# A change to a kernel

A Trainium2 kernel in raw Bass. Each change is traced through the code before it is run; then its result is given, and at the end why.

## The inputs

From the reference program:

~~~python
D_MODEL = 1024
BATCH = 1
SEQ = 1024
DEPTH = 1
D_MIX = D_MODEL
POOL_WIDTH = D_MIX // 4
POOL_WINDOWS = (2, 4, 8, 16)
N_POOL_GROUPS = len(POOL_WINDOWS)
POOL_GROUP_DIM = POOL_WIDTH // N_POOL_GROUPS
SSD_WIDTH = D_MIX - POOL_WIDTH
SSD_HEAD_DIM = 64
SSD_HEADS = SSD_WIDTH // SSD_HEAD_DIM
SSD_GROUPS = 4
SSD_HEADS_PER_GROUP = SSD_HEADS // SSD_GROUPS
SSD_STATE = 128
SSD_CONV = 4
SSD_CHUNK = 128
SSD_CONV_DIM = SSD_WIDTH + 2 * SSD_GROUPS * SSD_STATE
IN_PROJ_DIM = POOL_WIDTH + SSD_WIDTH + SSD_CONV_DIM + SSD_HEADS
N_EXPERT_GROUPS = 4
EXPERTS_PER_GROUP = 8
N_EXPERTS = N_EXPERT_GROUPS * EXPERTS_PER_GROUP
TOP_K = 2
EXPERT_FF = 512
MOE_BLOCK = 128
NORM_EPS = 1e-6
N_MIXERS = 4
HEAD_DIM = 64
N_Q_HEADS = D_MODEL // HEAD_DIM
N_KV_HEADS = 4
GQA_GROUP = N_Q_HEADS // N_KV_HEADS
ATTN_Q_DIM = N_Q_HEADS * HEAD_DIM
ATTN_KV_DIM = N_KV_HEADS * HEAD_DIM
ATTN_IN_DIM = ATTN_Q_DIM + 2 * ATTN_KV_DIM
SWA_WINDOW = 128
SWA_BLOCK = 128
MOBA_BLOCK = 256
def setup_inputs(seed=0):
    out = dict(first_inputs(seed))
    for name, value in second_inputs(seed + 1).items():
        if name != "x":
            out[name + "_2"] = value
    return out
def setup_inputs(seed=0):
    import zlib
    import numpy as np
    out = dict(_drawn_inputs(seed))
    spreads = {}
    factors = {'b_group': 6.06,
     'b_router': 4.984,
     'norm_mix_2': 5.799,
     'norm_ffn_2': 4.076,
     'swa_sinks_2': 31.464}
    for name, (base, spread) in spreads.items():
        noise = np.random.default_rng([zlib.crc32(name.encode()), seed]).standard_normal(out[name].shape)
        drawn = base * np.exp(spread * noise) if base else spread * noise
        out[name] = __import__('jax').numpy.asarray(drawn.astype(out[name].dtype))
    for name, factor in factors.items():
        out[name] = (out[name] * factor).astype(out[name].dtype)
    return out
~~~

## The kernel

This version passes the check below. Parts that the changes do not touch are left out, as marked.

~~~python
from contextlib import ExitStack, contextmanager
import concourse.bass as bass
from concourse import mybir
import numpy as np
ALU = mybir.AluOpType
ACT = mybir.ActivationFunctionType
AX = mybir.AxisListType
F32 = mybir.dt.float32
F32R = mybir.dt.float32r
I32 = mybir.dt.int32
P = 128
T = 1024
D = 1024
KT = D // P
NT = T // P
HALF = 512
POOL_T, SSD_T, CONV_T = 2, 6, 14
CONV = 4
HEADS, HD, GROUPS, STATE = 12, 64, 4, 128
HPG = HEADS // GROUPS
CH = 128
NCH = T // CH
EG, EPG = 4, 8
NE = EG * EPG
# ... lines 25 to 29 left out
UT = KT + FF // P
NPAIR, RING = UT // 2, 17
# ... lines 32 to 34 left out
FF_PARTS = (8, 8, 6)
# ... lines 36 to 38 left out
MOD_FIRST = 6
# ... lines 40 to 58 left out
class Lane:
    def __init__(self, stage, key):
        self.stage, self.key = stage, key
        self.sem = stage.sem("n_" + key)
        self.count, self.i, self.per, self.base, self.loops = CREDIT, None, 0, 0, 0
    def start(self, eng):
        self.e = eng
        eng.sem_inc(self.sem, CREDIT)
# ... lines 67 to 69 left out
    def __call__(self, ins, name=None):
        ins.then_inc(self.sem, 1)
# ... lines 72 to 75 left out
    def settle(self):
        self.e.wait_ge(self.sem, self.at())
# ... lines 78 to 91 left out
class Stage:
# ... lines 93 to 103 left out
    def sb(self, name, shape, dt=F32):
        return self.ctx.enter_context(self.nc.sbuf_tensor(f"{self.name}_{name}", shape, dt))
    def ps(self, name, shape, dt=F32):
        return self.ctx.enter_context(self.nc.psum_tensor(f"{self.name}_{name}", shape, dt))
    def sem(self, name):
        self.sems.append(self.ctx.enter_context(self.nc.semaphore(f"{self.name}_{name}")))
        return self.sems[-1]
    def block(self):
        return self.nc.Block()
    def wait(self, eng, lane, name, i=None):
        count, per, trips = self.counts.get((self.name, lane.key, name), (CREDIT + 1, 0, 0))
        if trips and i is None:
            i = trips - 1
        eng.wait_ge(lane.sem, count + per * i if trips and per else count)
class Steps:
    def __init__(self, st, lead, owner):
        self.lead, self.owner = lead, owner
        self.sem = {n: st.sem("s_" + n) for names in owner.values() for n in names}
    def start(self, e, eng):
        for n in self.owner[eng]:
            e.sem_inc(self.sem[n], self.lead)
    def done(self, ins, name):
        ins.then_inc(self.sem[name], 1)
    def skip(self, e, name):
        e.sem_inc(self.sem[name], 1)
    def wait(self, e, name, step):
        e.wait_ge(self.sem[name], step + (self.lead + 1))
class Gemm:
    def __init__(self, st, kt=KT, psum=True):
        self.st = st
        self.raw = st.sb("w_raw", [P, 2, kt * P])
# ... lines 135 to 138 left out
        self.s_loaded = [st.sem(f"w_loaded{b}") for b in range(2)]
        self.s_first, self.s_hi, self.s_split, self.s_mult, self.s_emptied = (
            st.sem(n) for n in ("w_first_hi", "w_hi", "w_split", "w_mult", "w_emptied"))
    def banks(self):
        self.acc = [self.st.ps(f"acc{b}", [P, T]) for b in range(2)]
    def load(self, sp, i, base, b, src, kt=KT):
        sp.wait_ge(self.s_split, 2 * i + (base + b + 1))
        sp.dma_start(self.raw[:, b, 0:kt * P], src).then_inc(self.s_loaded[b], 16)
    def split(self, pool, i, base, b, kt=KT):
        raw, hi, lo = (x[:, b, 0:kt * P] for x in (self.raw, self.hi, self.lo))
# ... lines 149 to 151 left out
        pool.tensor_copy(hi, raw).then_inc(self.s_hi, 1)
        pool.wait_ge(self.s_hi, 2 * i + (base + b + 1))
        pool.tensor_tensor(lo, raw, hi.bitcast(F32), ALU.subtract).then_inc(self.s_split, 1)
    def first(self, sp=None, by=None, srcs=()):
        for b in range(2):
            if sp:
                sp.dma_start(self.raw[:, b, :], srcs[b]).then_inc(self.s_loaded[b], 16)
            if by:
                if b == 0:
                    by.sem_inc(self.s_split, 2)
                by.wait_ge(self.s_loaded[b], 16)
                by.nop(nofuse=True)
                by.tensor_copy(self.hi[:, b, :], self.raw[:, b, :]).then_inc(self.s_first, 1)
                by.wait_ge(self.s_first, b + 1)
                by.tensor_tensor(self.lo[:, b, :], self.raw[:, b, :], self.hi[:, b, :].bitcast(F32), ALU.subtract).then_inc(self.s_split, 1)
    def after_first(self, pool):
        pool.wait_ge(self.s_split, 4)
        pool.sem_inc(self.s_hi, 2)
    def mult(self, pe, i, base, b, xh, xl, kt=KT, hs=(0, HALF), before=None, to=None):
# ... lines 171 to 189 left out
class Kernel:
# ... lines 191 to 197 left out
    def build(self, upto=None):
        nc = self.nc
        with ExitStack() as ctx:
            sb = lambda n, s, d=F32: ctx.enter_context(nc.sbuf_tensor(n, s, d))
# ... lines 202 to 204 left out
            self.x = sb("x_res", [P, KT, T])
# ... lines 206 to 209 left out
            self.acs_dram = nc.dram_tensor("acs_scratch", (NCH, HEADS, CH), F32).ap()
            self.h_dram = nc.dram_tensor("h_scratch", (T, D), F32).ap()
# ... lines 212 to 217 left out
            with self.stage("moew") as self.weights:
                self.raw = self.weights.sb("raw", [P, RING, 2 * D])
                self.xg, self.idx = self.weights.sb("xg", [P, D]), self.weights.sb("idx", [P, 1], I32)
                self.s_w = [self.weights.sem(f"w{p}") for p in range(UT // 2)]
                self.s_idx, self.s_g = self.weights.sem("idx"), self.weights.sem("gathered")
# ... lines 223 to 237 left out
    def rstd(self, st, sq_sum, total, rstd, name="rstd", after=None):
# ... lines 239 to 248 left out
        def act(e):
            st.wait(e, st.dve, name + "_inv")
            st.act(e.activation(rstd[:, :], rstd[:, :], ACT.Sqrt), name)
# ... lines 252 to 273 left out
        def act(e):
            if shift is not None:
                st.wait(e, st.dve, "mod")
            for k in range(KT):
                st.wait(e, st.dve, f"scaled{k}")
                if shift is None:
                    st.act(e.activation(self.xh[:, k, :], tmp[:, k % 4, :], ACT.Copy), f"hi{k}")
                else:
                    st.act(e.activation(self.xh[:, k, :], tmp[:, k % 4, :], ACT.Identity, bias=shift[:, k:k + 1]), f"hi{k}")
# ... lines 283 to 286 left out
    def sum_squares(self, st, sq, acc, ready, each=lambda e, k: None):
        def act(e):
            ready(e)
            for k in range(KT):
                if k >= 2:
                    st.wait(e, st.dve, f"sq_added{k - 2}")
                each(e, k)
                st.act(e.activation(sq[:, k % 2, :], self.x[:, k, :], ACT.Square), f"sq{k}")
# ... lines 295 to 303 left out
    def modulation(self, st, wa, silu_c, s_wa, first, trips, per=3):
        s_ada = st.sem("ada")
# ... lines 306 to 323 left out
    def mixer_in(self):
# ... lines 325 to 327 left out
        PAD, NB, WA = 16, 4, 5
# ... lines 329 to 333 left out
        with self.stage("in") as st:
            g = Gemm(st)
            raw = st.sb("raw", [P, 2, PAD + T])
# ... lines 337 to 342 left out
            s_wp, s_c, s_acs = st.sem("wp"), st.sem("c"), st.sem("acs")
            s_wa = [st.sem(f"wa{b}") for b in range(4)]
            turn = st.ps("turn", [P, 2 * HALF])
# ... lines 346 to 349 left out
            sums, root, ada_bias = st.sb("sums", [P, NT]), st.sb("root", [P, NT]), st.sb("bias", [P, 3 * MOD_FIRST])
            s_cols, s_first_ada = st.sem("cols"), st.sem("first_ada")
            s_x, s_first_wa = [st.sem(f"x{t}") for t in range(NT)], [st.sem(f"first_wa{n}") for n in range(WA)]
            halves = [slice(h * HALF, (h + 1) * HALF) for h in range(2)]
            ada_load, ada_dve, ada_finish, s_ada = self.modulation(st, wa, turn, s_wa, 3 * MOD_FIRST, CONV_T // 2, 4)
            mixes = st.ps("mix", [P, 2 * HALF])
            mix = [mixes[:, h] for h in halves]
            turned = {("raw", t): (turn, mixes)[(t + t // NB) % 2] for t in range(NT)}
# ... lines 358 to 363 left out
            with st.block() as blk:
                @blk.sync
                def _(e):
# ... lines 367 to 372 left out
                    def weights(b):
                        e.dma_start(g.raw[:, b, :], W[b]).then_inc(g.s_loaded[b], 16)
# ... lines 375 to 393 left out
                    st.wait(e, st.act, f"raw{NT - 1}")
# ... lines 395 to 420 left out
                def _(e):
                    st.pe.start(e)
                    e.sem_inc(g.s_mult, 2)
# ... lines 424 to 435 left out
                    def product(b, h, k):
                        for t, (w, v) in enumerate(((g.hi, self.xh), (g.hi, self.xl), (g.lo, self.xh))):
                            m = e.matmul(g.acc[b][:, halves[h]], w[:, b, k * P:(k + 1) * P], v[:, k, halves[h]],
                                         start=(k == 0 and t == 0), stop=(k == KT - 1 and t == 2))
                        return m
# ... lines 441 to 495 left out
                def _(e):
# ... lines 497 to 506 left out
                    def raw_out(t):
                        st.wait(e, st.pe, f"raw{t}")
# ... lines 509 to 516 left out
                    def high(n):
                        h, k = FIRST[n]
                        st.wait(e, st.dve, f"scaled{h}{k}")
                        st.act(e.activation(self.xh[:, k, halves[h]], tmp[n % 4], ACT.Identity, bias=self.mod[:, k:k + 1]), f"hi{h}{k}")
# ... lines 521 to 578 left out
                    for j in range(POOL_T):
                        gate(1 + j)
                        for h in range(2):
# ... lines 582 to 584 left out
                            st.act(e.activation(wrk[:, j, h * HALF:(h + 1) * HALF], mix[h][:, :], ACT.Copy,
                                                scale=self.col("pool_scale", j)), f"pool_out{j}{h}")
# ... lines 587 to 594 left out
                def _(e):
                    st.dve.start(e)
                    e.sem_inc(g.s_emptied, 2)
                    e.sem_inc(s_ada, 4)
# ... lines 599 to 615 left out
                    def diagonal(q):
                        st.wait(e, st.act, f"root{q}")
# ... lines 618 to 629 left out
                    def low(n):
                        h, k = FIRST[n]
                        st.wait(e, st.act, f"hi{h}{k}")
                        st.dve(e.scalar_tensor_tensor(self.xl[:, k, halves[h]], tmp[n % 4], self.mod[:, k:k + 1],
                                                      self.xh[:, k, halves[h]].bitcast(F32), ALU.add, ALU.subtract), f"lo{h}{k}")
# ... lines 635 to 744 left out
    def ssd(self):
# ... lines 746 to 749 left out
        with self.stage("ssd") as st:
# ... lines 751 to 762 left out
            s_fill, s_zeros, s_state0, s_skip = (st.sem(n) for n in ("fill", "zeros", "state0", "skip"))
            s_row = [st.sem(f"row{b}") for b in range(3)]
# ... lines 765 to 779 left out
            with st.block() as blk:
                @blk.sync
                def _(e):
                    for c in range(NCH):
                        row = self.acs_dram[c].rearrange("h t -> (h t)").unsqueeze(0).to_broadcast([P, HEADS * CH])
                        if c >= 3:
                            wait(e, "y", c - 3)
                        e.dma_start(ce[c % 3], row).then_inc(s_row[c % 3], 16)
# ... lines 788 to 863 left out
                def _(e):
                    steps.start(e, "act")
                    e.preload_act_table(ACT.Exp)
                    def exps(c):
                        b, row = c % 2, ce[c % 3]
# ... lines 869 to 946 left out
    def mixer_out(self):
        x, acc, ins = self.x, self.acc_sq, self.ins
        xbc, zs, Q = self.xbc, self.zs, T // 4
        R = EG + NE
        with self.stage("mixout") as st:
# ... lines 952 to 961 left out
            s_x, s_wr = st.sem("x"), st.sem("wr")
# ... lines 963 to 965 left out
            with st.block() as blk:
                @blk.sync
                def _(e):
                    for b in range(2):
                        e.sem_inc(g.s_loaded[b], 16)
# ... lines 971 to 976 left out
                def _(e):
# ... lines 978 to 981 left out
                    scale, shift = self.mod[:, 32:40], self.mod[:, 24:32]
                    st.pool(e.tensor_tensor(self.w_route[:, :, :], wr[:, :, :], scale.unsqueeze(2).to_broadcast([P, KT, R]), ALU.mult))
# ... lines 984 to 990 left out
                def _(e):
                    st.pe.start(e)
                    e.sem_inc(g.s_mult, 2)
# ... lines 994 to 1009 left out
                    def product(b, h, k):
                        for t, (w, xs) in enumerate(((g.hi, self.xh), (g.hi, self.xl), (g.lo, self.xh))):
                            m = e.matmul(g.acc[b][:, halves[h]], w[:, b, k * P:(k + 1) * P], xs[:, k, halves[h]],
                                         start=(k == 0 and t == 0), stop=(k == KT - 1 and t == 2))
                        return m
                    def first_products():
                        e.wait_ge(g.s_split, 4)
                        e.wait_ge(g.s_emptied, 2)
                        for n in range(len(first) + LAG):
                            if n < len(first):
# ... lines 1020 to 1024 left out
                                m = product(0, h, k)
                                if n == len(first) - 1:
                                    m.then_inc(g.s_mult, 1)
                            if n >= LAG:
                                m = product(1, *first[n - LAG])
# ... lines 1030 to 1048 left out
                def _(e):
                    st.act.start(e)
                    e.wait_ge(self.s_w_first, 32)
                    for b in range(2):
                        e.activation(g.hi[:, b, :], self.w_first[:, b, :], ACT.Copy).then_inc(g.s_first, 1)
# ... lines 1054 to 1057 left out
                    for h, j in steps:
                        st.wait(e, st.dve, f"normed{h}{j}")
                        st.act(e.activation(self.xh[:, POOL_T + j, halves[h]], y(h, j), ACT.Copy), f"hi{h}{j}")
# ... lines 1061 to 1067 left out
                def _(e):
                    st.dve.start(e)
                    e.sem_inc(g.s_emptied, 2)
                    e.sem_inc(g.s_split, 2)
                    def split(b):
                        e.wait_ge(g.s_first, b + 1)
                        e.tensor_tensor(g.lo[:, b, :], self.w_first[:, b, :], g.hi[:, b, :].bitcast(F32), ALU.subtract).then_inc(g.s_split, 1)
# ... lines 1075 to 1080 left out
                    def low(h, j):
                        st.wait(e, st.act, f"hi{h}{j}")
                        st.dve(e.tensor_tensor(self.xl[:, POOL_T + j, halves[h]], y(h, j), self.xh[:, POOL_T + j, halves[h]].bitcast(F32), ALU.subtract), f"lo{h}{j}")
                    for n, (h, j) in enumerate(steps):
# ... lines 1085 to 1087 left out
                        if n:
                            low(*steps[n - 1])
                    low(*steps[-1])
# ... lines 1091 to 1104 left out
    def tables(self, sb):
# ... lines 1106 to 1108 left out
        self.end_of = sb("end_of", [P, NE], I32)
        self.groups = sb("groups", [P, 1], I32)
        self.rows = sb("rows", [P, NGRP + 2], I32)
        self.w_route, self.b_route = sb("w_route", [P, KT, EG + NE]), sb("b_route", [P, EG + NE])
        self.lg = self.w_route[:, :, :].rearrange("p k r -> p (k r)")
    def route(self):
# ... lines 1115 to 1127 stand in the diff
                if name not in W:
                    W[name] = st.sb(name, [P, n])
                a = W[name][:, 0:n]
                if len(shape) == 2:
                    return a.rearrange("p (a b) -> p a b", b=shape[1])
                if len(shape) == 3:
                    return a.rearrange("p (a b c) -> p a b c", b=shape[1], c=shape[2])
                return a
            both, one_g = buf("both", NT * NE), buf("one_g", 2 * NT, NB)
            g_exp, e_exp = buf("g_exp", NT, EG), buf("e_exp", NT)
            expert = buf("expert", 1)
            lg = self.lg.rearrange("p (t r) -> p t r", r=R)
            with st.block() as blk:
                @blk.sync
                def _(e):
                    e.dma_start(self.late[:, :], ins["consts"][:, NEARLY:NCONST]).then_inc(s_late, 16)
                    for n in range(2 * NPAIR):
                        o, p = n // NPAIR, n % NPAIR
# ... lines 1146 to 1151 stand in the diff
                    st.pe.start(e)
                    for t in range(NT):
                        m = e.matmul(small[:, t:t + 1], self.acc_sq[:, t * P:(t + 1) * P], self.const("ones")[:, 0:1], start=True, stop=True)
                    st.pe(m, "sums")
                    def turn(t):
                        if t >= 2:
                            st.wait(e, st.act, f"htok{t - 2}")
# ... lines 1159 to 1171 stand in the diff
                            st.wait(e, st.dve, f"one_p{n // NT}")
                        m = e.matmul(small[:, NT:NT + NB], one_p[:, n, :], one_g[:, n, :], start=(n == 0), stop=(n == 2 * NT - 1))
                    st.pe(m, "rows")
                    st.wait(e, st.dve, "expert")
                    m = e.matmul(small[0:1, P:2 * P], expert, self.const("ident"), start=True, stop=True)
                    st.pe(m, "expert_row")
                @blk.scalar
# ... lines 1179 to 1195 stand in the diff
                    st.act(e.activation(e_exp, e_exp, ACT.Exp), "e_exp")
                @blk.gpsimd
                def _(e):
# ... lines 1199 to 1206 stand in the diff
                @blk.vector
                def _(e):
                    dve = st.dve
                    dve.start(e)
                    def do(ins, name=None):
                        dve(ins, name)
                        dve.settle()
# ... lines 1214 to 1216 left out
                    def first_largest(v, n, onehot, most):
                        eq, low = buf(f"eq{n}", NT, n), buf("low", NT)
                        do(e.tensor_reduce(most, v, AX.X, ALU.max))
                        do(e.tensor_tensor(eq, v, over(most.unsqueeze(2), NT, n), ALU.is_equal))
# ... lines 1221 to 1226 stand in the diff
                    do(e.reciprocal(root[:, :], root[:, :]), "inv")
                    st.wait(e, st.act, "root")
                    do(e.tensor_tensor(lg, lg, over(root[:, :].unsqueeze(2), NT, R), ALU.mult))
                    do(e.tensor_tensor(lg, lg, over(self.b_route[:, :].unsqueeze(1), NT, R), ALU.add))
                    g_one, g_most = buf("g_one", NT, EG), buf("g_most", NT)
                    first_largest(lg[:, :, 0:EG], EG, g_one, g_most)
                    do(e.tensor_tensor(g_exp, lg[:, :, 0:EG], over(g_most.unsqueeze(2), NT, EG), ALU.subtract), "g_arg")
                    el = lg[:, :, EG:].rearrange("p t (g x) -> p t g x", g=EG)
                    prod, within = buf("prod", NT, EG, EPG), buf("within", NT, EPG)
# ... lines 1236 to 1238 left out
                    one, most = [buf(f"one{k}", NT, EPG) for k in range(2)], [buf(f"most{k}", NT) for k in range(2)]
# ... lines 1240 to 1242 left out
                    do(e.tensor_tensor(e_exp, most[1], most[0], ALU.subtract), "e_arg")
                    hot = [buf(f"hot{k}", NT, EG, EPG) for k in range(2)]
                    for k in range(2):
                        do(e.tensor_tensor(hot[k], over(one[k].unsqueeze(2), NT, EG, EPG), g_wide, ALU.mult))
                    flat = [buf(f"hot{k}", NT * NE) for k in range(2)]
                    do(e.tensor_tensor(both, flat[0], flat[1], ALU.add), "chosen")
                    st.wait(e, st.pe, "ranked")
                    rank, tot = buf("rank", NT, NE), one_p[:, NT:NT + 2, :].rearrange("p a b -> p (a b)").rearrange("p (t x) -> p t x", x=NE)
                    upto, cnt = buf("prod", NT, NE), buf("cnt", NE)
                    do(e.tensor_copy(tot, ranks[:, NT * NE:2 * NT * NE].rearrange("p (t x) -> p t x", x=NE)))
                    do(e.memset(upto[:, 0, :], 0.0))
                    for t in range(1, NT):
# ... lines 1255 to 1271 stand in the diff
                    for k in range(2):
                        do(e.tensor_tensor(flat[k], flat[k], buf("rank", NT * NE), ALU.mult))
                        do(e.tensor_reduce(slot[:, k * NT:(k + 1) * NT], buf(f"hot{k}", NT, NE), AX.X, ALU.add))
                    in_block, blocks = buf("in_block", 2 * NT), buf("blocks", 2 * NT)
# ... lines 1276 to 1283 left out
                    ended = buf("ended", NE)
                    do(e.tensor_scalar(ended, end, self.const("tokid")[:, 0:1], None, ALU.is_le))
                    do(e.tensor_reduce(expert, ended, AX.X, ALU.add))
                    do(e.tensor_scalar(expert, expert, float(NE - 1), None, ALU.min), "expert")
                    do(e.tensor_copy(self.slots[:, :], slot))
                    do(e.tensor_copy(self.end_of[:, :], end))
                    begun, ng = buf("begun", NGRP), buf("ng", 1)
                    do(e.tensor_tensor(begun, over(end[:, NE - 1:NE], NGRP), self.const("group_steps"), ALU.is_gt))
# ... lines 1292 to 1297 left out
                    psum_, den = buf("g_sum", NT), buf("den", NT)
# ... lines 1299 to 1305 left out
    def expert_pair(self, x, p):
        src, at = (self.ins["w13"], 2 * P * p) if p < KT // 2 else (self.ins["w2"], 2 * P * (p - KT // 2))
        return src[x, at:at + 2 * P, :].rearrange("(a p) d -> p a d", p=P)
    def experts(self):
        raw, s_w = self.raw, self.s_w
# ... lines 1311 to 1314 left out
        with self.stage("moe") as st:
            wup, wdown = self.x, st.sb("wdown", [P, FF // P, D])
# ... lines 1317 to 1322 left out
            xturn, aturn = st.ps("xturn", [P, D]), st.ps("aturn", [P, HALF])
            s_copied = [st.sem(f"copied{p}") for p in range(NPAIR)]
            s_upfree, s_downfree = st.sem("up_free"), st.sem("down_free")
            s_silu, s_act, s_aturn, s_at, s_yout = (st.sem(n) for n in ("silu", "act", "aturn", "at", "yout"))
            s_sent = [st.sem(f"sent{b}") for b in range(CT)]
            s_xturn = st.sem("xturn")
            s_xt = {k: st.sem("xt_" + k) for k in ("act", "dve")}
            ngroups = lambda e: e.value_load(self.groups[0:1, 0:1], min_val=0, max_val=NGRP - 1)
            expert = lambda e, v: e.value_load(self.expert_of[0:1, bass.ds(v, 1)], min_val=0, max_val=NE - 1)
            place = lambda o, p: (NPAIR * o + p) % RING
            landed = lambda o, t, n: raw[:, bass.ds(place(o, t // 2), 1), D * (t % 2):D * (t % 2 + n)].rearrange("p a d -> p (a d)")
            flat = lambda w, t, n: w[:, t:t + n, :].rearrange("p t d -> p (t d)")
            rows = lambda j: slice(TOK * j, TOK * (j + 1))
            def copy_up(e, k, v, pieces, o, then=lambda: None):
                for n_, (t, n) in enumerate(pieces):
                    e.wait_ge(s_w[t // 2], 16 * o + 16)
# ... lines 1339 to 1341 left out
                    m = e.activation(to, src, ACT.Copy) if k == "act" else e.tensor_copy(to, src)
# ... lines 1343 to 1345 left out
            def copy_down(e, k, v, o):
                t, n = DOWN[k]
                e.wait_ge(s_w[t // 2], 16 * o + 16)
# ... lines 1349 to 1351 left out
                m = e.activation(to, src, ACT.Copy) if k == "act" else e.tensor_copy(to, src)
                m.then_inc(s_copied[t // 2], n)
            def copy_x(e, k, g):
                e.wait_ge(s_xturn, g + 1)
                scale, shift = self.mod[:, 32:40], self.mod[:, 24:32]
                half = range(KT // 2) if k == "act" else range(KT // 2, KT)
                for j in half:
                    to, src = xt[:, j, :], xturn[:, j * P:(j + 1) * P]
                    if k == "dve":
                        m = e.tensor_scalar(to, src, scale[:, j:j + 1], shift[:, j:j + 1], ALU.mult, ALU.add)
                    else:
                        m = e.activation(to, src, ACT.Identity, bias=shift[:, j:j + 1], scale=scale[:, j:j + 1])
                m.then_inc(s_xt[k], 1)
            with st.block() as blk:
                @blk.sync
                def _(e):
                    def load(x, p, was, gone):
                        e.wait_ge(s_copied[was], 2 * gone)
                        e.nop(nofuse=True)
                        e.wait_ge(s_w[p], 16 * x)
                        at = place(x, p)
                        dst = raw[:, at, :] if isinstance(at, int) else raw[:, bass.ds(at, 1), :].rearrange("p o d -> p (o d)")
# ... lines 1374 to 1383 stand in the diff
                        for p in range(NPAIR - 1):
                            load(i + 3, p, p + 1, gone)
                        load(i + 3, NPAIR - 1, 0, ended(i + 1))
# ... lines 1387 to 1392 left out
                def _(e):
                    n = ngroups(e)
                    def gather(g):
# ... lines 1396 to 1399 left out
                        e.indirect_dma_start(out=xg[:, :], out_offset=None, in_=self.h_dram,
# ... lines 1401 to 1413 left out
                def _(e):
                    n = ngroups(e)
                    e.sem_inc(s_upfree, KT)
                    e.sem_inc(s_downfree, FF // P)
# ... lines 1418 to 1466 left out
                def _(e):
                    n = ngroups(e)
                    e.preload_act_table(ACT.Silu)
                    for b in range(CT):
                        e.sem_inc(s_sent[b], 16)
# ... lines 1472 to 1474 left out
                    def copy_a(v):
                        e.wait_ge(s_aturn, v + 1)
                        e.activation(at[:, :, :].rearrange("p c t -> p (c t)"), aturn[:, 0:FW], ACT.Copy).then_inc(s_at, 1)
# ... lines 1478 to 1517 left out
                def _(e):
                    n = ngroups(e)
                    e.sem_inc(s_yout, 2)
# ... lines 1521 to 1555 left out
    def middle(self):
# ... lines 1557 to 1559 left out
        HT = NT // 2
# ... lines 1561 to 1564 left out
        with self.stage("mid") as st:
            g = Gemm(st, psum=False)
            g.acc = [st.ps(f"acc{b}", [P, HALF]) for b in range(2)]
            later = [st.sb(f"y{k}", [P, 2, D]) for k in range(2)]
            ys = lambda k, n: self.qkv[:, QKV - 2 * HT + 2 * n + k, :] if n < HT else later[k][:, n % 2, :]
            rows = [self.acc_sq[:, :].rearrange("p (r t) -> p r t", r=2), st.sb("rows1", [P, 2, HALF])]
            weigh = st.sb("weigh", [P, KT, 2])
            small, root, fold = st.sb("small", [P, 2, 2 * HT]), st.sb("root", [P, 2, 2 * HT]), st.sb("fold", [P, KT])
            diag = st.sb("diag", [P, HT, P])
            turned = [st.ps(f"turned{b}", [P, D]) for b in range(2)]
            sums, spread = st.ps("sums", [P, HALF]), st.ps("spread", [P, HALF])
            s_g = [st.sem(f"g{n}") for n in range(NT)]
# ... lines 1577 to 1580 left out
            with st.block() as blk:
# ... lines 1582 to 1593 left out
                def _(e):
                    def gather(n):
                        if n >= HT + 2:
                            st.wait(e, st.pe, f"turned{n - 2}")
# ... lines 1598 to 1615 left out
                def _(e):
                    st.pe.start(e)
                    e.sem_inc(g.s_mult, 2)
                    def turn(n):
                        st.wait(e, st.dve, f"mixed{n}")
                        if n >= 2:
                            st.wait(e, st.dve, f"x{n - 2}")
                        for k in range(KT):
                            m = e.transpose(turned[n % 2][:, k * P:(k + 1) * P], ys(0, n)[:, k * P:(k + 1) * P], self.const("ident"))
                        st.pe(m, f"turned{n}")
                    def square_sums(n):
                        st.wait(e, st.act, f"sq{n}")
                        if n == 0:
                            st.wait(e, st.dve, "weigh")
                        for k in range(KT):
                            m = e.matmul(sums[:, 2 * n:2 * n + 2], sq[:, n % 2, k * P:(k + 1) * P], weigh[:, k, :], start=(k == 0), stop=(k == KT - 1))
                        st.pe(m, f"sums{n}")
                    def spread_rows(h, r):
                        st.wait(e, st.dve, f"diag{h}{r}")
                        if (h, r) != (0, 1):
                            st.wait(e, st.act, {(0, 0): "rows01", (1, 1): "rows00", (1, 0): "rows11"}[h, r])
                        for t in range(HT):
                            m = e.matmul(spread[:, t * P:(t + 1) * P], self.const("ones"), diag[:, t, :], start=True, stop=True)
# ... lines 1639 to 1656 stand in the diff
                    product(0, 3)
                    turn(7)
                    square_sums(6)
                    product(0, 4)
                    square_sums(7)
                    for j in range(5, 9):
                        product(0, j)
                    spread_rows(1, 1)
                    product(0, 9)
                    product(0, 10)
                    spread_rows(1, 0)
                    product(0, 11)
                    product(1, 0, lambda k: st.wait(e, st.dve, f"lo1{k}"))
                    for j in range(1, QKV):
                        product(1, j)
                @blk.scalar
                def _(e):
                    st.act.start(e)
                    e.preload_act_table(ACT.Sqrt)
                    def scale(n):
                        e.wait_ge(s_g[n], 32)
                        y = ys(0, n)
                        st.act(e.activation(y, y, ACT.Copy, scale=self.gates[:, n:n + 1]), f"scaled{n}")
                    def square(n):
                        st.wait(e, st.dve, f"x{n}")
                        if n >= 2:
                            st.wait(e, st.pe, f"sums{n - 2}")
                        st.act(e.activation(t3(sq[:, n % 2, :]), x[:, :, tokens(n)], ACT.Square), f"sq{n}")
                    def high(h, ks):
                        if h == 0 and 0 in ks:
                            st.wait(e, st.dve, "fold")
                        for k in ks:
                            st.act(e.activation(self.xh[:, k, half(h)], x[:, k, half(h)], ACT.Copy, scale=fold[:, k:k + 1]), f"hi{h}{k}")
                    def roots(h):
                        st.wait(e, st.dve, f"squares{h}")
                        st.act(e.activation(root[:, h, :], small[:, h, :], ACT.Sqrt), f"root{h}")
# ... lines 1693 to 1712 stand in the diff
                    square(7)
                    high(1, range(4))
                    roots(1)
                    high(1, range(4, KT))
                    row(1, 1)
                    row(1, 0)
                @blk.vector
                def _(e):
                    st.dve.start(e)
                    e.sem_inc(g.s_emptied, 2)
# ... lines 1723 to 1727 left out
                    def mix(n):
                        st.wait(e, st.act, f"scaled{n}")
                        y0, y1 = ys(0, n), ys(1, n)
                        st.dve(e.scalar_tensor_tensor(y0, y1, self.gates[:, n + NT:n + NT + 1], y0, ALU.mult, ALU.add), f"mixed{n}")
                    def add(n):
                        st.wait(e, st.pe, f"turned{n}")
                        for k in range(KT):
                            xn = x[:, k, tokens(n)]
                            st.dve(e.scalar_tensor_tensor(xn, turned[n % 2][:, k * P:(k + 1) * P], gate[:, k:k + 1], xn, ALU.mult, ALU.add), f"x{n}")
                    def low(h, ks):
                        for k in ks:
                            st.wait(e, st.act, f"hi{h}{k}")
                            st.dve(e.scalar_tensor_tensor(self.xl[:, k, half(h)], x[:, k, half(h)], fold[:, k:k + 1],
                                                          self.xh[:, k, half(h)].bitcast(F32), ALU.mult, ALU.subtract), f"lo{h}{k}")
                    def squares(h):
                        st.wait(e, st.pe, f"sums{HT * h + HT - 1}")
                        both = sums[:, 2 * HT * h:2 * HT * (h + 1)].rearrange("p (t r) -> p r t", r=2)
                        one, two = small[:, h, 0:HT], small[:, h, HT:]
                        st.dve(e.tensor_scalar(one, both[:, 0, :], 1.0 / D, EPS, ALU.mult, ALU.add))
# ... lines 1747 to 1749 left out
                        st.dve(e.scalar_tensor_tensor(two, both[:, 1, :], 1.0 / D, one, ALU.mult, ALU.mult))
# ... lines 1751 to 1756 left out
                    def diagonals(h, r):
                        st.wait(e, st.act, f"root{h}")
                        if (h, r) != (0, 1):
                            st.wait(e, st.pe, {(0, 0): "spread01", (1, 1): "spread00", (1, 0): "spread11"}[h, r])
                        for t in range(HT):
                            at = HT * r + t
                            st.dve(e.tensor_scalar(diag[:, t, :], self.const("ident"), root[:, h, at:at + 1], None, ALU.mult), f"diag{h}{r}")
# ... lines 1764 to 1773 left out
                        st.dve(e.scalar_tensor_tensor(xn, xn, self.col("final_norm_w", k), rows[h][:, 0, :], ALU.mult, ALU.mult))
                    mix(0)
                    e.wait_ge(self.s_spill, 16 * (KT + 1))
                    for n in range(HT):
# ... lines 1778 to 1794 stand in the diff
                    evict(0, 5)
                    low(1, range(4, KT))
                    evict(0, 6)
                    diagonals(1, 1)
                    for j in range(7, QKV):
                        evict(0, j)
                        if j == 9:
                            diagonals(1, 0)
# ... lines 1803 to 1809 left out
    def attention(self):
        qkv, QT, G4 = self.qkv, Q_HEADS * HD // P, Q_HEADS // KV_HEADS
        K0, V0, NU, NP = QT, QT + 2, NT * KV_HEADS // 2, 6
        with self.stage("att") as st:
# ... lines 1814 to 1822 left out
            tp, op = st.ps("turned", [P, 2 * HALF]), st.ps("o", [P, 2 * HALF])
            s_setup, s_vturned, s_vtok = (st.sem(n) for n in ("setup", "v_turned", "vtok"))
            owner = {"pe": ("scores", "turned", "pv"), "act": ("exp", "pt_prev", "pt_odd", "o_hi"),
# ... lines 1826 to 1839 left out
            with st.block() as blk:
                @blk.gpsimd
                def _(e):
                    start(e, "pool")
                    for u in range(NU):
                        for j, g in both(u):
                            wait(e, "rden", u)
                            wait(e, "turned", g - 2)
# ... lines 1848 to 1851 left out
                def _(e):
# ... lines 1853 to 1861 left out
                    def turns(u, i):
# ... lines 1863 to 1873 left out
                        done(m, "turned")
# ... lines 1875 to 1901 left out
                def _(e):
# ... lines 1903 to 1913 left out
                    def odd(u):
                        wait(e, "turned", both(u)[1][1])
                        wait(e, "pv", u - 1)
                        done(e.activation(pt[2][:, rest(u // 2)], tp[:, rest(u // 2)], ACT.Copy), "pt_odd")
                    def high(u):
                        wait(e, "pv", u)
                        x = slice(G4 * (u % 2), G4 * (u % 2) + G4)
                        done(e.activation(self.xh[:, x, cols(u // 2)], heads(op[:, u % 2 * HALF:u % 2 * HALF + HALF]), ACT.Copy), "o_hi")
                    for to, s in ((tp, 0), (op, 1)):
                        e.wait_ge(s_vturned, 2)
                        e.activation(vtok[:, NT // 2 * s:NT // 2 * (s + 1), :].rearrange("p t d -> p (t d)"), to[:, :], ACT.Copy).then_inc(s_vtok, 1)
                    exps(0, 0)
                    exps(0, 1)
                    for u in range(NU):
# ... lines 1928 to 1933 left out
                        else:
                            wait(e, "turned", both(u)[0][1])
                            wait(e, "pv", u - 2)
                            done(e.activation(pt[u % 2][:, 0:HALF], tp[:, 0:HALF], ACT.Copy), "pt_prev")
                        if u + 1 < NU:
                            exps(u + 1, 1)
                        if u:
                            high(u - 1)
                    odd(NU - 1)
                    high(NU - 1)
                @blk.vector
                def _(e):
# ... lines 1946 to 1949 left out
                    def score(u):
                        n = u // 2
                        wait(e, "scores", u)
                        for j, g in both(u):
                            wait(e, "turned", g - NP)
                            done(e.scalar_tensor_tensor(heads(p[:, g % NP, :])[:, :, keys(n)], heads(sc[j % 2][:, :])[:, :, keys(n)], HD ** -0.5,
                                                        bias[:, G4 * j:G4 * j + G4, keys(n)], ALU.mult, ALU.add), "scored")
                    def maximum(u):
# ... lines 1958 to 1963 left out
                        done(e.tensor_tensor(esink[:, pair(u), :], neg[:, pair(u), :], nsink[:, pair(u), :], ALU.subtract), "shift")
# ... lines 1965 to 1969 left out
                    def low(u):
                        wait(e, "o_hi", u)
                        x = slice(G4 * (u % 2), G4 * (u % 2) + G4)
                        done(e.tensor_tensor(self.xl[:, x, cols(u // 2)], heads(op[:, u % 2 * HALF:u % 2 * HALF + HALF]),
                                             self.xh[:, x, cols(u // 2)].bitcast(F32), ALU.subtract), "o_lo")
# ... lines 1975 to 1982 left out
                    for u in range(NU):
# ... lines 1984 to 1987 left out
                        wait(e, "turned", both(u)[0][1])
# ... lines 1989 to 1997 left out
    def tail(self):
        x, acc_sq, ins = self.x, self.acc_sq, self.ins
        ah, al = self.xh, self.xl
        HT, LASTW = NT // 2, FF_PARTS[-1]
        with self.stage("ff") as st:
# ... lines 2003 to 2008 left out
            turned = [total, st.ps("turned", [P, D])]
            s_o = [st.sem(f"o{b}") for b in range(2)]
# ... lines 2011 to 2022 left out
            with st.block() as blk:
                @blk.sync
                def _(e):
# ... lines 2026 to 2042 left out
                    for b in range(2):
                        e.wait_ge(s_o[b], 16 * HT)
# ... lines 2045 to 2058 left out
                def _(e):
                    st.pe.start(e)
                    e.sem_inc(g.s_mult, 2)
# ... lines 2062 to 2084 left out
                    def turn(t):
                        h, at = t // HT, P * t
                        st.wait(e, st.act, f"z{h}{KT - 1}")
                        if t >= 2:
                            st.wait(e, st.act, f"otok{t - 2}")
                        for k in range(KT):
                            m = e.transpose(turned[t % 2][:, k * P:(k + 1) * P], x[:, k, at:at + P], self.const("ident"))
                        st.pe(m, f"turned{t}")
# ... lines 2093 to 2105 left out
                def _(e):
# ... lines 2107 to 2125 left out
                    def out(t):
                        st.wait(e, st.pe, f"turned{t}")
# ... lines 2128 to 2132 left out
                    def root(h):
# ... lines 2134 to 2154 left out
                def _(e):
                    st.dve.start(e)
                    e.sem_inc(g.s_emptied, 2)
# ... lines 2158 to 2298 left out
~~~

## The check

Each version is built for the chip and then run in the instruction-level simulator with its race detector on. The run must end, and the outputs must be finite and agree with the reference within bounds. A version can fail by a data race, a semaphore race, a deadlock, NaN or inf, wrong values, a read of memory that it has not written, or a refusal by the build. The simulator fills memory that was never written with NaN and refuses most reads of bytes that still belong to an earlier tile.

## Change 1, to the kernel above

~~~diff
--- before.py
+++ after.py
@@ -1115,13 +1115,13 @@
         ins, nc, x = self.ins, self.nc, self.x
         R, NB = EG + NE, NGRP + 2
         with self.stage("route") as st:
-            htok = st.sb("htok", [P, 2, D])
+            htok = lambda t: self.raw[:, 2 * NPAIR + t // 2, t % 2 * D:(t % 2 + 1) * D]
             root = st.sb("root", [P, NT])
             self.late, s_late = st.sb("late", [P, NCONST - NEARLY]), st.sem("late")
             one_p = st.sb("one_p", [P, 2 * NT, P])
             turned = [st.ps(f"turned{b}", [P, D]) for b in range(2)]
             ranks, small = st.ps("ranks", [P, HALF]), st.ps("small", [P, HALF])
-            s_h = [st.sem(f"h{b}") for b in range(2)]
+            s_h = st.sem("h")
             W = {}
             def buf(name, *shape):
                 n = int(np.prod(shape))
@@ -1146,6 +1146,11 @@
                         if o:
                             e.wait_ge(self.s_w[p], 16 * o)
                         e.dma_start(self.raw[:, n, :].rearrange("p (a d) -> p a d", a=2), self.expert_pair(o, p)).then_inc(self.s_w[p], 16)
+                    e.wait_ge(s_h, 16 * NT)
+                    for n in range(2 * NPAIR, RING):
+                        o, p = n // NPAIR, n % NPAIR
+                        e.wait_ge(self.s_w[p], 16 * o)
+                        e.dma_start(self.raw[:, n, :].rearrange("p (a d) -> p a d", a=2), self.expert_pair(o, p)).then_inc(self.s_w[p], 16)
                     e.wait_ge(self.s_spill, 16 * KT)
                 @blk.tensor
                 def _(e):
@@ -1159,13 +1164,13 @@
                         for k in range(KT):
                             m = e.transpose(turned[t % 2][:, k * P:(k + 1) * P], x[:, k, t * P:(t + 1) * P], self.const("ident"))
                         st.pe(m, f"turned{t}")
-                    for t in range(5):
+                    for t in range(6):
                         turn(t)
                     st.wait(e, st.dve, "chosen")
                     e.matmul(ranks[:, 0:NT * NE], self.const("before"), both, start=True, stop=True)
                     m = e.matmul(ranks[:, NT * NE:2 * NT * NE], self.const("ones"), both, start=True, stop=True)
                     st.pe(m, "ranked")
-                    for t in range(5, NT):
+                    for t in range(6, NT):
                         turn(t)
                     for n in range(2 * NT):
                         if n % NT == 0:
@@ -1179,17 +1184,14 @@
                 def _(e):
                     st.act.start(e)
                     e.preload_act_table(ACT.Sqrt)
-                    for b in range(2):
-                        e.sem_inc(s_h[b], 16)
                     st.wait(e, st.dve, "inv")
                     st.act(e.activation(root[:, :], root[:, :], ACT.Sqrt), "root")
                     st.act.settle()
                     for t in range(NT):
                         st.wait(e, st.pe, f"turned{t}")
-                        e.wait_ge(s_h[t % 2], 16 * (t // 2) + 16)
-                        st.act(e.activation(htok[:, t % 2, :], turned[t % 2][:, :], ACT.Copy, scale=root[:, t:t + 1]), f"htok{t}")
+                        st.act(e.activation(htok(t), turned[t % 2][:, :], ACT.Copy, scale=root[:, t:t + 1]), f"htok{t}")
                         st.act.settle()
-                        e.dma_start(self.h_dram[t * P:(t + 1) * P, :], htok[:, t % 2, :]).then_inc(s_h[t % 2], 16)
+                        e.dma_start(self.h_dram[t * P:(t + 1) * P, :], htok(t)).then_inc(s_h, 16)
                     st.wait(e, st.dve, "g_arg")
                     st.act(e.activation(g_exp, g_exp, ACT.Exp), "g_exp")
                     st.wait(e, st.dve, "e_arg")
@@ -1199,8 +1201,7 @@
                     st.wait(e, st.dve, "rows")
                     e.tensor_copy(self.idx[:, :], self.rows[:, 0:1]).then_inc(self.s_idx, 1)
                     e.wait_ge(self.s_idx, 1)
-                    for b in range(2):
-                        e.wait_ge(s_h[b], 16 * (NT // 2) + 16)
+                    e.wait_ge(s_h, 16 * NT)
                     e.nop(nofuse=True)
                     e.indirect_dma_start(out=self.xg[:, :], out_offset=None, in_=self.h_dram,
                                          in_offset=bass.IndirectOffsetOnAxis(ap=self.idx[:, 0:1], axis=0)).then_inc(self.s_g, 16)
@@ -1221,6 +1222,10 @@
                         do(e.scalar_tensor_tensor(eq, eq, -64.0, over(iota8[:, 0:n].unsqueeze(1), NT, n), ALU.mult, ALU.add))
                         do(e.tensor_reduce(low, eq, AX.X, ALU.min))
                         do(e.tensor_tensor(onehot, eq, over(low.unsqueeze(2), NT, n), ALU.is_equal))
+                    PADS = NE // 2
+                    run = [buf(f"run{b}", PADS + NE) for b in range(2)]
+                    for b in range(2):
+                        do(e.memset(run[b][:, 0:PADS], 0.0))
                     e.wait_ge(s_late, 16)
                     st.wait(e, st.pe, "sums")
                     do(e.tensor_scalar(root[:, :], small[:, 0:NT], 1.0 / D, EPS, ALU.mult, ALU.add))
@@ -1255,17 +1260,16 @@
                         do(e.tensor_tensor(upto[:, t, :], upto[:, t - 1, :], tot[:, t - 1, :], ALU.add))
                     do(e.tensor_tensor(cnt, upto[:, NT - 1, :], tot[:, NT - 1, :], ALU.add))
                     do(e.tensor_tensor(rank, ranks[:, 0:NT * NE].rearrange("p (t x) -> p t x", x=NE), upto, ALU.add))
-                    nb = buf("nb", NE)
+                    nb = run[0][:, PADS:]
                     do(e.tensor_scalar(nb, cnt, 1.0 / TOK, (TOK - 1) / (2.0 * TOK), ALU.mult, ALU.add))
                     do(e.tensor_scalar(nb, nb, ROUND, -ROUND, ALU.add, ALU.add))
-                    run = [buf("run0", NE), buf("run1", NE)]
-                    do(e.tensor_copy(run[0], nb))
+                    blocks_of = buf("nb", NE)
+                    do(e.tensor_copy(blocks_of, nb))
                     for n, w in enumerate((1, 2, 4, 8, 16)):
                         a, o = run[n % 2], run[1 - n % 2]
-                        do(e.tensor_copy(o[:, 0:w], a[:, 0:w]))
-                        do(e.tensor_tensor(o[:, w:], a[:, w:], a[:, 0:NE - w], ALU.add))
-                    end, start = run[1], buf("start", NE)
-                    do(e.tensor_tensor(start, end, nb, ALU.subtract))
+                        do(e.tensor_tensor(o[:, PADS:], a[:, PADS:], a[:, PADS - w:PADS - w + NE], ALU.add))
+                    end, start = run[1][:, PADS:], buf("start", NE)
+                    do(e.tensor_tensor(start, end, blocks_of, ALU.subtract))
                     do(e.tensor_scalar(start, start, float(TOK), None, ALU.mult))
                     do(e.tensor_tensor(rank, rank, over(start.unsqueeze(1), NT, NE), ALU.add))
                     slot = buf("slot", 2 * NT)
@@ -1374,10 +1378,6 @@
                         e.dma_start(dst.rearrange("p (a d) -> p a d", a=2), self.expert_pair(x, p)).then_inc(s_w[p], 16)
                     def ended(x):
                         return e.value_load(self.end_of[0:1, x:x + 1] if isinstance(x, int) else self.end_of[0:1, bass.ds(x, 1)], min_val=1, max_val=NTAB)
-                    for n in range(2 * NPAIR, RING):
-                        o, p = n // NPAIR, n % NPAIR
-                        e.wait_ge(s_w[p], 16 * o)
-                        e.dma_start(raw[:, n, :].rearrange("p (a d) -> p a d", a=2), self.expert_pair(o, p)).then_inc(s_w[p], 16)
                     load(2, NPAIR - 1, 0, ended(0))
                     with e.Fori(0, NE - 3) as i:
                         gone = ended(i)
@@ -1639,18 +1639,21 @@
                         st.pe(m, f"spread{h}{r}")
                     def product(h, j, before=None):
                         g.mult(e, j // 2, QKV * h, j % 2, self.xh, self.xl, hs=(HALF * h,), before=before, to=0)
-                    for n in range(HT):
-                        turn(n)
-                        if n:
-                            square_sums(n - 1)
-                    square_sums(HT - 1)
+                    turn(0)
+                    turn(1)
+                    turn(2)
+                    square_sums(0)
+                    turn(3)
+                    square_sums(1)
                     product(0, 0, lambda k: st.wait(e, st.dve, f"lo0{k}"))
+                    square_sums(2)
+                    square_sums(3)
+                    product(0, 1)
+                    spread_rows(0, 1)
                     turn(4)
-                    spread_rows(0, 1)
-                    product(0, 1)
+                    spread_rows(0, 0)
                     turn(5)
                     square_sums(4)
-                    spread_rows(0, 0)
                     product(0, 2)
                     turn(6)
                     square_sums(5)
@@ -1693,20 +1696,19 @@
                     def row(h, r):
                         st.wait(e, st.pe, f"spread{h}{r}")
                         st.act(e.activation(rows[h][:, r, :], spread[:, :], ACT.Copy), f"rows{h}{r}")
-                    scale(0)
                     for n in range(HT):
-                        if n < HT - 1:
-                            scale(n + 1)
+                        scale(n)
+                    for n in range(HT - 1):
                         square(n)
-                    high(0, range(4))
+                    high(0, range(KT))
+                    square(HT - 1)
+                    scale(4)
                     roots(0)
-                    high(0, range(4, KT))
-                    scale(4)
                     row(0, 1)
+                    scale(5)
+                    row(0, 0)
                     square(4)
-                    scale(5)
                     square(5)
-                    row(0, 0)
                     scale(6)
                     square(6)
                     scale(7)
@@ -1778,17 +1780,16 @@
                         if n < HT - 1:
                             mix(n + 1)
                         add(n)
-                    low(0, range(2))
+                    low(0, range(KT))
                     squares(0)
-                    low(0, range(2, 6))
+                    mix(HT)
                     diagonals(0, 1)
-                    low(0, range(6, KT))
+                    diagonals(0, 0)
                     for j in range(HT):
-                        mix(HT + j)
+                        if j:
+                            mix(HT + j)
                         evict(0, j)
                         add(HT + j)
-                        if j == 0:
-                            diagonals(0, 0)
                     evict(0, 4)
                     low(1, range(4))
                     squares(1)
~~~

### Trace

1. The diff, hunk by hunk.
 - Route: `htok` moves from a two-slot tile to `self.raw` slots 12 to 15. `s_h` becomes one semaphore.
 - Route sync: loads of ring slots 12 to 16 are added after `e.wait_ge(s_h, 16 * NT)`.
 - Route PE: six turns before "chosen" instead of five.
 - Route ACT: the credit on `s_h` and the wait before each `htok` are removed.
 - Route Pool: one wait of 128 on `s_h`.
 - Route DVE: `run0` and `run1` grow to 48 columns with 16 zeroed pads, the scan drops its copies, and `blocks_of` keeps the block counts.
 - Experts sync: the slot 12 to 16 loads are removed.
 - Middle: new orders on PE, ACT and DVE, touching `x`, `xh`, `xl`, `sq`, `sums`, `spread` and `diag`.

2. Ring slots. UT = 8 + 4 = 12, NPAIR = 6 and RING = 17. `2 * NPAIR + t // 2` gives 12, 12, 13, 13 up to 15, 15, and each slot has 2·D columns, so eight distinct rows of 1024 exist. With eight rows no slot is reused by a later `htok(t)`, so the removed wait had only the old two-slot reuse to guard. Weight loads n = 0..11 use slots 0 to 11 and stay apart from these.

3. Could the slot 12 load overwrite an `htok` row still being stored? Each store follows `st.act.settle()` and adds 16 to `s_h`, and eight stores add 128. The sync queue waits for 128, which is the whole total, so partial increments of later stores cannot stand in for an earlier one. The Trainium skill's DMA page warns of exactly that when DMAs share a semaphore, and here the full sum avoids it. The Pool gather waits for the same 128.

4. `s_w` for n = 12..16 has o = 2 and p = 0..4, waits for 32 (set by loads p and 6 + p), then rises to 48. In experts, `load(2, NPAIR - 1, ...)` has place 17 % 17 = 0 and waits for `s_w[5]` at 32, which loads 5 and 11 give. The removed loop had the same waits, now met earlier.

5. PE in route. `turn(5)` waits for "htok3". ACT makes htok3 after "root" and "turned3", neither of which needs "chosen". DVE reaches "chosen" through "inv", "root", "g_arg" and "e_arg" without any printed wait for htok4 to 7. That chain does not close on itself.

6. The scan. The pads 0..15 of both buffers are zeroed. With w = 1 the operand is `a[:, 15:47]`; with w = 4 it is 12:44; with w = 16 it is 0:32. Only columns 16 to 47 are written, so the pads stay zero. n = 4 reads run0 and writes run1, so `end = run[1][:, PADS:]` is the full prefix sum. run0 is overwritten at n = 1, but `blocks_of` was copied before that, and `start` subtracts the copy. Each `do` settles. The values are right.

7. Middle, the PE order against the others, looking for a cycle.
 - `turn(2)` needs mixed2 and x0; `square_sums(0)` needs square(0), which needs x0; `turn(3)` needs mixed3 and x1. DVE runs mix 0, 1, add 0, mix 2, add 1, mix 3, add 2, add 3, so all are reachable.
 - `product(0, 0)` needs `lo0k`, which needs `hi0k`. ACT reaches `high(0, range(KT))` after square(2), which needs x2 and sums0. Both are ahead of the product.
 - `square_sums(3)` needs square(3), which needs x3 and sums1. `squares(0)` then runs, followed by roots(0), while mix(4) needs scale(4), placed before roots(0).
 - diagonals(0,1), spread(0,1), row(0,1), spread(0,0) and row(0,0) follow one another, with diagonals(0,0) between spread(0,1) and spread(0,0). `turn(4)` needs mixed4, made before diagonals(0,1). `turn(5)` needs mixed5, after evict(0,0) and add(4), and spread(0,0) comes before `turn(5)`.
 - The body of `evict` is left out. On the printed lines no cycle appears.

8. What does each ACT instruction wait for in the new order? ACT runs scale 0..3, square 0, 1, 2, then `high(0, 0..7)`, then square(3). The operand of `high` is `x[:, k, half(h)]` with h = 0, the 512 columns of token tiles 0 to 3. `add(n)` writes `xn = x[:, k, tokens(n)]`, so tile 3 belongs to half 0; `squares(0)` waiting for `sums{HT - 1}` = sums3 fits that split.

9. Which wait orders `high(0, ...)` after `add(3)`? Its only wait is `st.wait(e, st.dve, "fold")`. The latest DVE wait ahead of it is square(2)'s "x2". Before the change, `square(3)` with its wait for "x3" stood ahead of `high(0, range(4))`, and that wait covered every later read. The move takes the cover away.

10. Could "fold" be late enough to cover x3? The DVE sequence from `mix(0)` through the four adds to `low(0, range(KT))` is printed in full, as are the bodies of `mix` and `add`. None of them writes `fold`, and `low(0, 0)` reads it. So it is written ahead of `mix(0)`, and its count is below that of x3.

11. Could another path order them? square(2) also waits for sums0, which PE issues after `turn(2)`; that carries mixed2, x0 and sq0, but not x3. `scale(3)` waits for the gather `s_g[3]`. `add(3)` waits for turned3, which PE issues after `square_sums(0)`, and nothing from there returns to ACT. No edge joins `add(3)` to `high(0, k)` in either direction. DVE and ACT are separate queues, as the Trainium skill's architecture page says, ordered only by semaphores.

12. The overlap by hand: after x2, DVE works through eight `scalar_tensor_tensor` writes to columns 384..511 of k = 0..7. Meanwhile ACT finishes square(2) and reads columns 0..511 of k = 0, 1 and on. This is a read beside an unordered write of SBUF. `low(0, k)` later subtracts the stored high part from final `x`, so a stale high part would partly cancel; the values might stay near, but the race remains.

13. The second half: `high(1, range(4))` follows square(7), which waits for x7, so it is covered. `sq` reuse by square(3) waits for sums1, and square(4) for sums2. The single `diag` buffer waits for "spread01" before the (0,0) rows are written. These hold.

14. Weighing: the route changes hold and no cycle is seen. The missing x3 ordering before `high(0, ...)` is present on every schedule. The forecast is a data race on `x` tile 3 between ACT's `high(0, k)` and DVE's `add(3)`.

Verdict before the run: it fails with a data race (chance of passing: 4 in 100).

### Result

The version failed with a data race.

~~~text
RaceCondition: Single-core race (core 0)
WRITE(x_res) without proper synchronization with prior op READ(x_res) which is Activation instruction #817, but this WRITE is only synchronized with Activation instructions through #814.
Prior Instruction I-7386 : ACT Activation wait:S[mid_n_dve]>=403 out=[dt.float32r@xh_set:[[8192, 128], [1, 512]]] in=[dt.float32@x_res_set:[[8192, 128], [1, 512]], 0, dt.float32@mid_fold_set:[[8, 128], [1, 1]], 0] func=ActivationFunctionType.Copy  update:S[mid_n_act]++1
Current Instruction I-7492 : DVE TensorScalarPtr wait:S[mid_n_pe]>=405 out=[dt.float32@x_res_set+384:[[8192, 128], [1, 128]]] in=[dt.float32@mid_turned1_set:[[1024, 128], [1, 128]], dt.float32@mod_set+40:[[48, 128], [1, 1]], dt.float32@x_res_set+384:[[8192, 128], [1, 128]]] op0=AluOpType.mult reverse0=False op1=AluOpType.add reverse1=False apply_transpose=False is_tensor_scalar_addr=False is_scalar_tensor_tensor=True is_tensor_tensor_scan=False negate_second_output=False  update:S[mid_n_dve]++1
~~~

## Trying a fix

Steps 8 to 12 found it: Activation #817, I-7386, is `high(0, 0)`, whose read of 512 `x_res` columns I-7492 of `add(3)` overwrites from 384. ACT must wait for `x3` first; a wait there keeps the new order, whereas moving `square(HT - 1)` ahead would undo it.

~~~diff
--- before.py
+++ after.py
@@ -1701,4 +1701,5 @@
                     for n in range(HT - 1):
                         square(n)
+                    st.wait(e, st.dve, f"x{HT - 1}")
                     high(0, range(KT))
                     square(HT - 1)
~~~

The wait orders every `high(0, k)` after the last write of `add(3)`, and so `low(0, k)` too, through its wait for `hi0k`. `add(3)` needs turned3 and mixed3, which rest on square(0), scale(3) and x1, all ahead of the new wait on ACT, so no cycle arises. The remaining risk is a fault that this race hid: `turn(4)` now follows `product(0, 1)`, and the order of gathers and splits on Pool is left out. Chance of passing: 86 in 100.

The patched version passed the check.

The run confirms that a wait for "x3" ahead of `high(0, range(KT))` removes the race, and it met no deadlock from the left-out Pool order; the patched version was not run on a chip. The patch cures the fault and keeps the new order. It gives up the overlap of `high(0, k)` with `add(3)`. Putting `square(HT - 1)` back ahead of `high` would also serve, at the cost of that part of the change.

## Why change 1 failed

The deciding rule comes from the code and the Trainium skill's architecture overview: engines run independently, and unsynchronised access to one memory is a real hazard. Before the change, `square(3)` and its wait for "x3" stood ahead of `high(0, range(4))` and protected these reads. A chip could store high parts of an old `x`. `low` subtracts them from the final `x`, so the error is likely lost precision; its size is not run.

The trace in hindsight. Steps 8 to 11 decided it. Step 10 placed "fold", whose writing lines are left out, by elimination; the message bears it out: 405 is the wait for "turned3", PE's fifth signal, which puts the starting credit at 400, so 403 is DVE's third signal, before the eight writes of any `add` can have ended. Step 11's path through `square_sums(0)` matches #814, which is square(0) when `high`'s first instruction is #817. The absence of a cycle in step 7 rested partly on the left-out `evict`; the pass of the patched version supports it. That pass also agrees with steps 2 to 6 and 13 in the simulator, though no run tested those hunks alone. The partial cancelling in step 12 stays not run.

To carry over. When an instruction is moved ahead of another on the same engine, list the waits that the other one carried, and check that the moved instruction is still ordered, by its own wait or by a path through others, against every access on another engine that conflicts with its reads or writes.
